# A change to a kernel

A Trainium2 kernel in raw Bass. Each change is traced through the code before it is run; then its result is given, and at the end why.

## The inputs

From the reference program:

~~~python
D_MODEL = 2048
BATCH = 1
SEQ = 256
DEPTH = 1
DEC_BATCH = 8
DEC_SEQ = 8
PAST_LEN = 256
PAGE_SIZE = 128
GLA_HEADS = 4
GLA_DK = 128
GLA_DV = 256
GLA_GATE_RANK = 16
GLA_TAU = 16.0
GLA_CHUNK = 64
GLA_WIDTH = GLA_HEADS * GLA_DV
NSA_HEADS = 16
NSA_KV = 4
NSA_GROUP = NSA_HEADS // NSA_KV
NSA_HD = 64
NSA_WIDTH = NSA_HEADS * NSA_HD
CMP_LEN = 32
CMP_STRIDE = 16
CMP_HIDDEN = 2 * NSA_HD
SEL_LEN = 64
SEL_TOPN = 16
WINDOW = 512
Q_BLOCK = 128
ROPE_THETA = 10000.0
MIX_WIDTH = GLA_WIDTH + NSA_WIDTH
D_FF = 5632
LN_EPS = 1e-5
ALPHA = (2.0 * DEPTH) ** 0.25
BETA = (8.0 * DEPTH) ** -0.25
NEG = -1e30
SPLIT_SIZES = (GLA_HEADS * GLA_DK, GLA_HEADS * GLA_DK, GLA_WIDTH, GLA_GATE_RANK, GLA_WIDTH,
               NSA_WIDTH, NSA_KV * NSA_HD, NSA_KV * NSA_HD, NSA_KV * NSA_HD, NSA_KV * NSA_HD,
               NSA_KV * NSA_HD, NSA_KV * NSA_HD, NSA_HEADS * 3)
IN_WIDTH = sum(SPLIT_SIZES)
SPLIT_POINTS = tuple(int(p) for p in np.cumsum(SPLIT_SIZES)[:-1])
~~~

The reference program's inputs, by name, type and shape:

~~~text
x_prompt: float32 [1, 256, 2048]
x_sample: float32 [8, 8, 2048]
cache_cmp_kv: float32 [1, 20, 128, 2, 4, 64]
cache_slc_kv: float32 [1, 20, 128, 2, 4, 64]
cache_win_kv: float32 [1, 8, 256, 2, 4, 64]
state_gla: float32 [1, 8, 4, 128, 256]
page_table: int32 [8, 2]
w_ffn1_in: float32 [1, 2048, 11264]
w_ffn1_out: float32 [1, 5632, 2048]
w_in: float32 [1, 2048, 5696]
w_gla_gate2: float32 [1, 16, 512]
b_gla_gate2: float32 [1, 512]
gla_norm_g: float32 [1, 256]
cmp_pos: float32 [1, 2, 32, 64]
cmp_w1: float32 [1, 2, 2048, 128]
cmp_w2: float32 [1, 2, 128, 64]
w_out: float32 [1, 2048, 2048]
w_ffn2_in: float32 [1, 2048, 11264]
w_ffn2_out: float32 [1, 5632, 2048]
ln_g: float32 [1, 3, 2048]
ln_b: float32 [1, 3, 2048]
~~~

## The kernel

This version passes the check below. Parts that the changes do not touch are left out, as marked.

~~~python
from contextlib import ExitStack
import numpy as np
import concourse.bass as bass
from concourse import mybir
from concourse.alu_op_type import AluOpType as ALU
ACT = mybir.ActivationFunctionType
F32 = mybir.dt.float32
F32R = mybir.dt.float32r
U8 = mybir.dt.uint8
I32 = mybir.dt.int32
AX = mybir.AxisListType
P = 128
D = 2048
KD = D // P
TP, NB, TS = 256, 8, 8
T = TP + NB * TS
PAST, PAGE = 256, 128
NPG = PAST // PAGE
# ... lines 19 to 22 left out
GH, DV = 4, 256
NH, KV, G, HD = 16, 4, 4, 64
CL, CS = 32, 16
NC = (TP - CL) // CS + 1
# ... lines 27 to 32 left out
NEG = -1e30
FLOOR = -5e29
LEVELS = 8
GW = PAST + 16
C_GA, C_GR, C_NQ, C_KV, C_NG = 2048, 2064, 3088, 4112, 5648
T_GQ, T_GK, T_GV, T_GR, T_NQ, T_KV, NT = 0, 4, 8, 16, 24, 32, 44
T_OG = 0
K_ID, K_MEAN, K_RMS, K_ROT, K_COS, K_SIN = 0, 128, 256, 384, 512, 832
K_RESET, K_CAUSAL, K_CMP, K_NEW, K_SEQ = 1152, 1472, 1984, 2016, 2064
# ... lines 42 to 62 left out
    for qt in range(2):
# ... lines 64 to 95 left out
        L = Layer()
        L.nc, L.A, L.O, L.ctx = nc, A, O, ctx
        L.scope = ctx
        def sem(name):
            return ctx.enter_context(nc.semaphore(name))
        def sb(name, shape, dt=F32, scope=None):
            return (scope or ctx).enter_context(nc.sbuf_tensor(name, shape, dt))
        L.sem, L.sb = sem, sb
        L.bank = [ctx.enter_context(nc.psum_tensor(f"bank{i}", [P, 512], F32)) for i in range(8)]
        L.cst = sb("cst", [P, K_ALL])
        L.lvl = sb("lvl", [P, LEVELS, T], U8)
        L.ln_g = sb("ln_g", [P, 3, KD])
        L.ln_b = sb("ln_b", [P, 3, KD])
        L.xT = sb("xT", [P, KD, T])
        L.raw = [sb(f"raw{a}", [P, KD * P]) for a in range(2)]
        L.proj = sb("proj", [P, NT, T])
        L.gate = sb("gate", [P, T])
        L.loaded = [sem(f"loaded{a}") for a in range(2)]
        L.mixw_loaded = [sem(f"mixw_loaded{a}") for a in range(2)]
        L.hi = [sem(f"hi{a}") for a in range(2)]
        L.split = [sem(f"split{a}") for a in range(2)]
        L.multiplied = [sem(f"multiplied{a}") for a in range(2)]
        L.taken = [sem(f"taken{a}") for a in range(2)]
        L.added = [sem(f"added{a}") for a in range(2)]
        L.hidden_made = sem("hidden_made")
        L.cst_loaded = sem("cst_loaded")
        L.stored = sem("stored")
        L.n_stored = 0
        L.q = 0
        L.q_own = 0
        L.y = 0
        L.h = 0
# ... lines 128 to 134 left out
            L.kv_tok = sb("kv_tok", [P, 3, 12 * P], scope=mixing)
# ... lines 136 to 141 left out
                L.k_cmp = sb("k_cmp", [P, NB + 1, 2, 16], scope=s)
                L.v_small = sb("v_small", [16, 3, NB + 1, 256], scope=s)
# ... lines 144 to 156 left out
    L.operands = ExitStack()
    L.xh = L.sb("xh_" + when, [P, KD, T], F32R, L.operands)
    L.xl = L.sb("xl_" + when, [P, KD, T], F32R, L.operands)
    L.wh = [L.sb(f"wh{a}_{when}", [P, KD * P], F32R, L.operands) for a in range(2)]
    L.wl = [L.sb(f"wl{a}_{when}", [P, KD * P], F32R, L.operands) for a in range(2)]
def load_inputs(L):
    nc, A, bank = L.nc, L.A, L.bank
    scope = ExitStack()
    with scope:
        x_tok = L.proj[:].rearrange("p k t -> p (k t)")[:, 0:3 * D].rearrange("p (t d) -> p t d", t=3)
        x_loaded, turned, hi_made, bank_free = (
            L.sem("x_loaded"), L.sem("x_turned"), L.sem("x_hi_made"), L.sem("x_bank_free"))
        levels = L.proj[:, 24:32].bitcast(I32)
        levels_loaded = L.sem("levels_loaded")
        ident = L.cst[:, K_ID:K_ID + P]
# ... lines 172 to 219 left out
def multiply_unit(L, pe, q, a, nk, moving, first_wait=None):
# ... lines 221 to 230 left out
        last = pe.matmul(out, L.wl[a][:, w], hi[:, k], start=False, stop=(k == nk - 1))
# ... lines 232 to 251 left out
    scope = ExitStack()
# ... lines 253 to 354 left out
def layer_norm(L, n):
    nc, bank, xT = L.nc, L.bank, L.xT
    last = n == 2
    mean_ready, centred, squared, summed, root, scaled, shifted, hi_made, lo_made, kept, warm = (
        L.sem(f"ln{n}_{s}") for s in ("mean", "centred", "squared", "summed", "root", "scaled",
                                     "shifted", "hi", "lo", "kept", "warm"))
    ones = L.cst[:, K_MEAN:K_MEAN + P]
    scope = ExitStack()
    with scope:
        sq, z, work = L.proj[:, 0:4], L.proj[:, 4:8], L.proj[:, 8:11]
        with nc.Block() as block:
# ... lines 366 to 375 left out
            def _(act):
# ... lines 377 to 382 left out
                for k in range(KD):
# ... lines 384 to 388 left out
                    act.activation(out, xT[:, k], ACT.Identity, scale=L.ln_g[:, n, k:k + 1],
                                   bias=L.ln_b[:, n, k:k + 1]).then_inc(shifted, 1)
# ... lines 391 to 420 left out
def projection(L):
# ... lines 422 to 433 left out
    scope = ExitStack()
    with scope:
        w_small = L.sb("w_small", [P, KD, 80], scope=scope)
        cleared = L.sem("w_small_cleared")
        with nc.Block() as block:
# ... lines 439 to 468 left out
            def _(pe):
# ... lines 470 to 473 left out
                for k in range(KD):
                    mm = pe.matmul(L.bank[2][0:80, 0:T], w_small[:, k], L.xT[:, k],
# ... lines 476 to 491 left out
def turn_projection(L):
    nc, A, O, bank, proj = L.nc, L.A, L.O, L.bank, L.proj
    roped = [T_NQ + i for i in range(8)] + [T_KV + i for i in (0, 1, 4, 5, 8, 9)]
    NR = len(roped)
    ident = L.cst[:, K_ID:K_ID + P]
    rotated, by_cos, by_sin, rope_done = (L.sem("rope_" + s) for s in ("rotated", "cos", "sin", "done"))
    turned, turned_out = L.sem("turned"), L.sem("turned_out")
    L.kv_stored = L.sem("kv_stored")
    jobs = [("v", t, n) for t in range(3) for n in range(2)] + \
           [("kv", t, n) for t in range(3) for n in range(3)] + [("g", t, 0) for t in range(3)]
    with ExitStack() as scope:
        xc = L.sb("rope_xc", [P, 2, T], scope=scope)
        xs = L.sb("rope_xs", [P, 2, T], scope=scope)
        with nc.Block() as block:
            @block.tensor
            def _(pe):
# ... lines 508 to 512 left out
                for i, (what, t, n) in enumerate(jobs):
# ... lines 514 to 519 left out
                    if what == "g":
                        mm = pe.transpose(b[0:rows, 0:48], L.gate[0:48, t * P:t * P + rows],
                                          ident[0:48, 0:48])
                    else:
                        base = (T_GV if what == "v" else T_KV) + 4 * n
                        for j in range(4):
                            mm = pe.transpose(b[0:rows, j * P:(j + 1) * P],
# ... lines 527 to 558 left out
            def _(sp):
# ... lines 560 to 563 left out
                for t in range(3):
                    for n, what in enumerate(("cmp", "slc", "win")):
                        sp.wait_ge(turned_out, 6 + 3 * t + n + 1)
                        if t < 2:
                            dst = O[what + "_p"][0, 0, t * P:(t + 1) * P].rearrange("r s k d -> r (s k d)")
                            src = L.kv_tok[:, t, n * 512:(n + 1) * 512]
# ... lines 570 to 582 left out
        self.eng, self.sem, self.n = eng, sem, 0
# ... lines 584 to 588 left out
def gla(L, s):
    nc, A, O, bank, proj = L.nc, L.A, L.O, L.bank, L.proj
# ... lines 591 to 604 left out
    ident = L.cst[:, K_ID:K_ID + P]
# ... lines 606 to 649 left out
    diff, made_e, made_q, made_k, scored, merged = (L.sem("gla_lv_" + x) for x in
                                                    ("diff", "e", "q", "k", "scored", "merged"))
    made_abs = L.sem("gla_lv_abs")
    with nc.Block() as block:
        @block.vector
        def _(dve):
            dve.memset(att, 0.0).then_inc(merged, 1)
            for lv in range(LEVELS + 1):
                if lv > 0:
                    S = 1 << lv
# ... lines 660 to 707 left out
        def _(pe):
            for lv in range(LEVELS + 1):
# ... lines 710 to 713 left out
                for h in range(GH):
# ... lines 715 to 718 left out
                    if lv == LEVELS:
                        mm = pe.matmul(b[:, 0:P], kl[:, h, 0:P], ql[:, h, P:TP], start=True, stop=True)
                    else:
                        for t in range(3 if lv <= 3 else 2):
                            rows = P if t < 2 else NS
                            c = slice(t * P, t * P + rows)
                            mm = pe.matmul(b[0:rows, c], kl[:, h, c], ql[:, h, c], start=True, stop=True)
                    mm.then_inc(scored, 1)
    decayed, eb_made, q_in, k_out, turned, k_tok_made, o_ready, o_taken = (
# ... lines 728 to 741 left out
    with nc.Block() as block:
# ... lines 743 to 777 left out
        def _(act):
# ... lines 779 to 789 left out
            for i in range(2):
                act.wait_ge(sp_ready, i + 1)
                act.activation(s_prompt[:, 2 * i:2 * i + 2], bank[i][:].rearrange("p (h v) -> p h v", h=2),
                               ACT.Copy).then_inc(sp_taken, 1)
# ... lines 794 to 796 left out
        def _(sp):
# ... lines 798 to 806 left out
            sp.wait_ge(st_made, GH * NB)
            sp.dma_start(O["gla_s"][0, NB - 1].rearrange("h k v -> k h v"), s_new[(NB - 1) % 2]
                         ).then_inc(st_out[(NB - 1) % 2], 16)
# ... lines 810 to 812 left out
            for i in range(2):
                sp.wait_ge(st_out[i], 16 * NB // 2)
            sp.wait_ge(L.stored, 16 * L.n_stored)
        @block.tensor
        def _(pe):
            pe.wait_ge(k_out, 1)
            for t in range(3):
                rows = P if t < 2 else NS
                for h in range(GH):
                    mm = pe.transpose(bank[t][0:rows, h * P:(h + 1) * P], KL[:, h, t * P:t * P + rows], ident)
                mm.then_inc(turned, 1)
# ... lines 824 to 839 left out
            for b in range(NB):
                pe.wait_ge(st_in[b % 2], 16 * (b // 2 + 1))
                for n in range(2 * GH):
                    h, c = n // 2, n % 2
                    at = (b * 2 * GH + n) * TS
# ... lines 845 to 854 left out
            for h in range(GH):
                for t in range(2):
                    mm = pe.matmul(bank[h // 2][:, (h % 2) * DV:(h % 2 + 1) * DV],
                                   k_tok[:, t, h * P:(h + 1) * P], L.v_gla[:, t, h * DV:(h + 1) * DV],
                                   start=(t == 0), stop=(t == 1))
                if h % 2:
                    mm.then_inc(sp_ready, 1)
            pe.wait_ge(squared, 1)
            pe.wait_ge(st_made, GH * NB)
            for h in range(GH):
                for c in range(2):
                    mm = pe.matmul(ms_bank[h][:, 0:T], L.cst[:, K_RMS:K_RMS + P], sq[:, 2 * h + c],
                                   start=(c == 0), stop=(c == 1))
            mm.then_inc(ms_ready, 1)
    v, r, t = QL, KL, att
    nd, na, silu = L.sem("gla_n_dve"), L.sem("gla_n_root"), L.sem("gla_n_silu")
    with nc.Block() as block:
        @block.scalar
        def _(act):
            act.wait_ge(nd, GH)
            act.activation(t, v, ACT.Sqrt).then_inc(na, 1)
            act.activation(sq[:], proj[:, T_GR:T_GR + 2 * GH], ACT.Silu).then_inc(silu, 1)
        @block.vector
        def _(dve):
# ... lines 879 to 890 left out
            for n in range(2 * GH):
                ch(dve.tensor_tensor(og[:, n], og[:, n], r[:, n // 2], ALU.mult))
            ch.settle()
            dve.wait_ge(silu, 1)
            for n in range(2 * GH):
                ch(dve.scalar_tensor_tensor(out=proj[:, T_OG + n], in0=og[:, n], scalar=norm_g[:, n % 2:n % 2 + 1],
                                            in1=sq[:, n], op0=ALU.mult, op1=ALU.mult))
            ch.settle()
def compress(L, s):
    nc, A, O, bank = L.nc, L.A, L.O, L.bank
    NQ = NB + 1
    LT = CL // 2
    ident = L.cst[:, K_ID:K_ID + P]
    rows = [L.sb(f"cmp_rows{i}", [P, 2, KV, 2, HD], scope=s) for i in range(2)]
    R = [L.sb(f"cmp_turned{n}", [P, NQ, KV, P], scope=s) for n in range(2)]
    w1 = [L.raw[n][:].rearrange("p (l m) -> p l m", m=P) for n in range(2)]
    w2 = L.sb("cmp_w2", [P, 2, HD], scope=s)
    pos = L.sb("cmp_pos_rows", [32, P], scope=s)
    posT = L.sb("cmp_pos_cols", [P, 32], scope=s)
    bias = L.sb("cmp_bias", [P, 2], scope=s)
    hid = [L.sb(f"cmp_hid{n}", [P, NQ, KV, NC], scope=s) for n in range(2)]
    table = L.sb("table", [1, NB * NPG], I32, scope=s)
    scratch = nc.dram_tensor("gate_scratch", [NB * TS, 48], F32, kind="Internal").ap()
    w_in, table_in, gate_out, small_in = (L.sem("cmp_" + x) for x in ("w", "table", "gate", "small"))
    rows_in = [L.sem(f"cmp_rows_in{i}") for i in range(2)]
    taken = [L.sem(f"cmp_taken{n}") for n in range(2)]
    turned, cleared, pos_turned, pos_taken, biased, bias_taken, hidden, acted, k_ready, v_ready, done = (
        L.sem("cmp_" + x) for x in ("turned", "cleared", "pos_turned", "pos_taken", "biased",
                                    "bias_taken", "hidden", "acted", "k", "v", "done"))
    with nc.Block() as block:
        @block.sync
        def _(sp):
            sp.dma_start(table[:], A["page_table"].rearrange("b p -> (b p)").unsqueeze(0)).then_inc(table_in, 16)
            sp.dma_start(pos[:], A["cmp_pos"][0].rearrange("s (l a) d -> (s l) (a d)", a=2)).then_inc(w_in, 16)
            for n in range(2):
                sp.dma_start(w1[n], A["cmp_w1"][0, n].rearrange("(l p) m -> p l m", p=P)).then_inc(w_in, 16)
                sp.dma_start(w2[:, n], A["cmp_w2"][0, n]).then_inc(w_in, 16)
            sp.dma_start(scratch, L.gate_tok[0:64, 2]).then_inc(gate_out, 16)
            sp.wait_ge(table_in, 16)
            for b in range(NQ):
                if b >= 2:
                    sp.wait_ge(turned, 2 * (b - 1))
                for g in range(NPG):
                    dst = rows[b % 2][g * 64:(g + 1) * 64].rearrange("m s k a d -> m (s k) a d")
                    if b < NB:
                        page = sp.value_load(table[0:1, b * NPG + g:b * NPG + g + 1], min_val=0,
                                             max_val=A["cache_cmp_kv"].shape[1] - 1)
                        src = A["cache_cmp_kv"][0, bass.ds(page, 1)].rearrange(
                            "o (m a) s k d -> (o m) a (s k) d", a=2)
                    else:
                        src = O["cmp_p"][0, 0, g * PAGE:(g + 1) * PAGE].rearrange("(m a) s k d -> m a (s k) d", a=2)
                    for r in range(2):
                        sp.dma_start(dst[:, :, r], src[:, r]).then_inc(rows_in[b % 2], 16)
            sp.wait_ge(cleared, 2)
            sp.wait_ge(gate_out, 16)
            for b in range(NB):
                for g, what in ((0, "slc_s"), (1, "win_s")):
                    src = O[what][0, b, (PAST - TS if g else 0):(PAST if g else TS), 1]
                    sp.dma_start(L.v_small[8:16, g, b], src.rearrange("t k d -> t (k d)")
                                 ).then_inc(small_in, 16)
            with nc.allow_non_contiguous_dma(reason="gates by (head, token)"):
                for h in range(NH):
                    sp.dma_start(L.gate_rows[h * TS:(h + 1) * TS],
                                 scratch[:, 3 * h:3 * h + 3].rearrange("(b t) r -> t b r", t=TS)
                                 ).then_inc(small_in, 16)
            sp.wait_ge(small_in, 16 * (2 * NB + NH))
        @block.tensor
        def _(pe):
            pe.wait_ge(w_in, 16 * 5)
            pe.transpose(bank[6][:, 0:32], pos[:], ident[0:32, 0:32]).then_inc(pos_turned, 1)
            pe.wait_ge(pos_taken, 1)
            for n in range(2):
                for l in range(LT):
                    mm = pe.matmul(bank[7][:, n:n + 1], w1[n][:, l], posT[:, n * LT + l:n * LT + l + 1],
                                   start=(l == 0), stop=(l == LT - 1))
            mm.then_inc(biased, 1)
            for b in range(NQ):
                pe.wait_ge(rows_in[b % 2], 32 * NPG * (b // 2 + 1))
                for n in range(2):
                    if b >= 1:
                        pe.wait_ge(taken[n], b)
                    for kv in range(KV):
                        mm = pe.transpose(bank[n][:, kv * P:(kv + 1) * P], rows[b % 2][:, n, kv].rearrange("p a d -> p (a d)"), ident)
                    mm.then_inc(turned, 1)
            for n in range(2):
                pe.wait_ge(taken[n], NQ)
            for n in range(2):
                for l in range(LT):
                    pe.matmul(bank[2 + n][:, 0:NB * KV * NC], w1[n][:, l],
                              R[n][:, 0:NB, :, l:l + 8 * (NC - 1) + 1:8].rearrange("p b k n -> p (b k) n"),
                              start=(l == 0), stop=(l == LT - 1))
                for l in range(LT):
                    mm = pe.matmul(bank[4 + n][:, 0:KV * NC], w1[n][:, l],
                                   R[n][:, NB, :, l:l + 8 * (NC - 1) + 1:8], start=(l == 0), stop=(l == LT - 1))
                mm.then_inc(hidden, 1)
            pe.wait_ge(acted, 2)
            for a in range(2):
                mm = pe.matmul(bank[0][a * HD:(a + 1) * HD, 0:NQ * 2 * NC], w2[:, 0],
                               hid[0][:, :, a:KV:2, :].rearrange("p b k n -> p b k n"), start=True, stop=True)
            mm.then_inc(k_ready, 1)
            pe.wait_ge(acted, 4)
            for b in range(NQ):
                if b >= 2:
                    pe.wait_ge(done, b)
                for kv in range(KV):
                    mm = pe.matmul(bank[6 + b % 2][0:NC, kv * HD:(kv + 1) * HD], hid[1][:, b, kv],
                                   w2[:, 1], start=True, stop=True)
                mm.then_inc(v_ready, 1)
        @block.scalar
        def _(act):
            act.wait_ge(pos_turned, 1)
            act.activation(posT[:], bank[6][:, 0:32], ACT.Copy).then_inc(pos_taken, 1)
            for i in range(0, 2 * NQ, 2):
                act.wait_ge(turned, i + 1)
                act.activation(R[0][:, i // 2].rearrange("p k m -> p (k m)"), bank[0][:], ACT.Copy
                               ).then_inc(taken[0], 1)
            act.wait_ge(bias_taken, 1)
            for n in range(2):
                act.wait_ge(hidden, n + 1)
                act.activation(hid[n][:, 0:NB].rearrange("p b k n -> p (b k n)"), bank[2 + n][:, 0:NB * KV * NC],
                               ACT.Gelu_apprx_tanh, bias=bias[:, n:n + 1]).then_inc(acted, 1)
                act.activation(hid[n][:, NB].rearrange("p k n -> p (k n)"), bank[4 + n][:, 0:KV * NC],
                               ACT.Gelu_apprx_tanh, bias=bias[:, n:n + 1]).then_inc(acted, 1)
        @block.vector
        def _(dve):
            dve.memset(L.k_cmp[:], 0.0).then_inc(cleared, 1)
            dve.memset(L.v_small[:], 0.0).then_inc(cleared, 1)
            dve.wait_ge(biased, 1)
            dve.tensor_copy(bias[:], bank[7][:, 0:2]).then_inc(bias_taken, 1)
            for i in range(1, 2 * NQ, 2):
                dve.wait_ge(turned, i + 1)
                dve.tensor_copy(R[1][:, i // 2].rearrange("p k m -> p (k m)"), bank[1][:]).then_inc(taken[1], 1)
            dve.wait_ge(k_ready, 1)
            dve.wait_ge(cleared, 2)
            dve.tensor_copy(L.k_cmp[:, :, :, 0:NC],
                            bank[0][:, 0:NQ * 2 * NC].rearrange("p (b k n) -> p b k n", b=NQ, k=2)
                            ).then_inc(done, 1)
            for b in range(NQ):
                dve.wait_ge(v_ready, b + 1)
                dve.tensor_copy(L.v_small[0:NC, 2, b], bank[6 + b % 2][0:NC, 0:256]).then_inc(done, 1)
def attention(L, s):
# ... lines 1032 to 1161 stand in the diff
                dve.reciprocal(st[:, 4], st[:, 3]).then_inc(summed, 1)
                dve.wait_ge(summed, 3 * i + 2)
                if i < NP_:
                    p, a, g, qt = items[i]
                    h = (2 * p + a) * G + g
                    gt = L.gate_tok[:, qt, 3 * h:3 * h + 3]
                else:
# ... lines 1169 to 1264 stand in the diff
    gla_rows = w[0:1024].rearrange("(k p) n -> p k n", p=P)
    nsa_rows = w[1024:2048].rearrange("(h a g d) n -> a d h g n", h=2, a=2, g=G)
    q0, y0 = L.q, L.y
    hi_made, lo_made = L.sem("mix_hi"), L.sem("mix_lo")
    NP = KD // 2
    scope = ExitStack()
    with scope:
        part = [L.proj[:, T_GR + a] for a in range(2)]
        with nc.Block() as block:
            @block.sync
            def _(sp):
                with sp.Fori(0, NP) as n:
                    for a in range(2):
                        sp.wait_ge(L.split[a], n + (q0 + 1))
                        cols = bass.ds(n * (2 * P) + a * P, P)
                        raw = L.raw[a][:].rearrange("p (k n) -> p k n", n=P)
                        sp.dma_start(raw[:, 0:8], gla_rows[:, :, cols]).then_inc(L.mixw_loaded[a], 16)
                        for h in range(2):
                            for half in range(2):
                                sp.dma_start(raw[half * HD:(half + 1) * HD, 8 + 4 * h:12 + 4 * h],
                                             nsa_rows[half, :, h, :, cols]).then_inc(L.mixw_loaded[a], 16)
            @block.scalar
            def _(act):
                for k in range(KD):
                    act.activation(L.xh[:, k], mix_tile(L, k), ACT.Copy).then_inc(hi_made, 1)
                with act.Fori(0, NP) as n:
                    take_parts(L, act, part, n + q0, n + y0, 1.0)
            @block.vector
            def _(dve):
                for k in range(KD):
                    dve.wait_ge(hi_made, k + 1)
                    dve.tensor_tensor(L.xl[:, k], mix_tile(L, k), L.xh[:, k].bitcast(F32), ALU.subtract
                                      ).then_inc(lo_made, 1)
                with dve.Fori(0, NP) as n:
                    split_pair(L, dve, n + q0, L.mixw_loaded, 5 * 16, n, KD)
            @block.tensor
            def _(pe):
                pe.wait_ge(lo_made, KD)
                with pe.Fori(0, NP) as n:
                    for a in range(2):
                        multiply_unit(L, pe, n + q0, a, KD, (L.xh, L.xl))
            @block.gpsimd
            def _(pool):
                with pool.Fori(0, NP) as n:
# ... lines 1309 to 1311 left out
def mix_tile(L, k):
    return L.proj[:, T_OG + k] if k < 8 else L.proj[:, T_NQ + k - 8]
def write_outputs(L):
    nc, O, bank = L.nc, L.O, L.bank
    turned, taken = L.sem("y_turned"), L.sem("y_taken")
    y_out = [L.sem(f"y_out{i}") for i in range(2)]
    ident = L.cst[:, K_ID:K_ID + P]
    with ExitStack() as scope:
        y = [L.sb(f"y{i}", [P, D], scope=scope) for i in range(2)]
        with nc.Block() as block:
            @block.tensor
            def _(pe):
                for t in range(3):
                    rows = P if t < 2 else T - TP
                    for c in range(4):
                        i = 4 * t + c
                        if i >= 4:
                            pe.wait_ge(taken, i - 3)
                        for j in range(4):
                            mm = pe.transpose(bank[i % 4][0:rows, j * P:(j + 1) * P],
                                              L.xT[:, 4 * c + j, t * P:t * P + rows], ident)
                        mm.then_inc(turned, 1)
            @block.scalar
            def _(act):
                for t in range(3):
                    rows = P if t < 2 else T - TP
                    for c in range(4):
                        i = 4 * t + c
                        act.wait_ge(turned, i + 1)
                        if t == 2:
                            act.wait_ge(y_out[0], 16)
                        act.activation(y[t % 2][0:rows, c * 512:(c + 1) * 512], bank[i % 4][0:rows, :],
                                       ACT.Copy).then_inc(taken, 1)
            @block.sync
            def _(sp):
                for t in range(3):
                    sp.wait_ge(taken, 4 * t + 4)
# ... lines 1349 to 1356 left out
_INS = ["x_prompt", "x_sample", "cache_cmp_kv", "cache_slc_kv", "cache_win_kv", "state_gla", "page_table",
        "w_ffn1_in", "w_ffn1_out", "w_in", "w_gla_gate2", "b_gla_gate2", "gla_norm_g", "cmp_pos", "cmp_w1",
        "cmp_w2", "w_out", "w_ffn2_in", "w_ffn2_out", "ln_g", "ln_b"]
_OUTS = [("y_p", (1, TP, D)), ("y_s", (NB, TS, D)),
         ("cmp_p", (1, 1, TP, 2, KV, HD)), ("slc_p", (1, 1, TP, 2, KV, HD)), ("win_p", (1, 1, PAST, 2, KV, HD)),
         ("gla_p", (1, 1, GH, P, DV)),
         ("cmp_s", (1, NB, TS, 2, KV, HD)), ("slc_s", (1, NB, TS, 2, KV, HD)), ("win_s", (1, NB, PAST, 2, KV, HD)),
         ("gla_s", (1, NB, GH, P, DV))]
def kernel(**inputs):
# ... lines 1366 to 1370 left out
    A = {n: nc.dram_tensor("in_" + n, a.shape, mybir.dt.from_np(a.dtype), kind="ExternalInput").ap()
         for n, a in arrays.items()}
    O = {n: nc.dram_tensor("out_" + n, shape, F32, kind="ExternalOutput").ap() for n, shape in _OUTS}
    build(nc, A, O)
    r = run_bass_kernel_spmd(nc, [{"in_" + n: a for n, a in arrays.items()}], core_ids=[0])
    return tuple(r.results[0]["out_" + n] for n, _ in _OUTS)
~~~

## The check

Each version is built for the chip and then run in the instruction-level simulator with its race detector on. The run must end, and the outputs must be finite and agree with the reference within bounds. A version can fail by a data race, a semaphore race, a deadlock, NaN or inf, wrong values, a read of memory that it has not written, or a refusal by the build. The simulator fills memory that was never written with NaN and refuses most reads of bytes that still belong to an earlier tile.

## Change 1, to the kernel above

~~~diff
--- before.py
+++ after.py
@@ -1032,130 +1032,145 @@
     nc, A, O, bank, proj = L.nc, L.A, L.O, L.bank, L.proj
     mix = proj[:, T_NQ:T_NQ + 8]
     ident = L.cst[:, K_ID:K_ID + P]
-    S = [L.sb(f"scores{i}", [P, 3, GW], scope=s) for i in range(2)]
-    PR = [L.sb(f"probs{i}", [P, 3, GW], scope=s) for i in range(2)]
+    S = [L.sb(f"scores{i}", [P, 2, GW], scope=s) for i in range(2)]
+    S_cmp = [L.sb(f"scores_cmp{i}", [P, 16], scope=s) for i in range(2)]
+    PR = [L.sb(f"probs{i}", [P, 2, GW], scope=s) for i in range(3)]
+    PR_cmp = [L.sb(f"probs_cmp{i}", [P, 16], scope=s) for i in range(3)]
     PT = [L.sb(f"probs_turned{i}", [P, 7, P], scope=s) for i in range(2)]
-    stat = [L.sb(f"stat{i}", [P, 5, 3], scope=s) for i in range(2)]
-    past = [L.sb(f"past{i}", [P, 2, NPG, 512], scope=s) for i in range(2)]
+    stat = [L.sb(f"stat{i}", [P, 5, 3], scope=s) for i in range(3)]
+    past = [L.sb(f"past{i}", [P, 2, NPG, 512], scope=s) for i in range(3)]
     KT = [L.sb(f"past_k{i}", [P, 2, 2, PAST], scope=s) for i in range(2)]
     table = L.sb("table2", [1, NB * NPG], I32, scope=s)
-    q_s = L.sb("q_sample", [P, 2, NB, G * TS], scope=s)
-    items = [(p, a, g, qt) for p in range(2) for g in range(G) for qt in range(2) for a in range(2)]
+    q_s = L.sb("q_sample", [P, 2, NB, 2, G * TS], scope=s)
+    items = [(p, a, g, qt) for qt in range(2) for p in range(2) for g in range(G) for a in range(2)]
     NP_, NI = len(items), len(items) + NB
+    turns = []
+    for i in range(NI):
+        if i + 2 >= NP_ and i + 2 < NI:
+            turns.append(-1 - (i + 2 - NP_))
+        turns.append(i)
+    turn_no = {x: n for n, x in enumerate(turns)}
     table_in = L.sem("att_table")
-    past_in = [L.sem(f"past_in{i}") for i in range(2)]
-    k_turned, k_taken, scored, masked, maxed, exped, summed, weighed, turned, taken, out_ready, out_taken, filled = (
-        L.sem("att_" + x) for x in ("k_turned", "k_taken", "scored", "masked", "maxed", "exped", "summed",
-                                    "weighed", "turned", "taken", "out_ready", "out_taken", "filled"))
+    past_in = [L.sem(f"past_in{i}") for i in range(3)]
+    scored, masked, maxed, exped, summed, weighed, turned, taken, out_ready, out_taken, filled = (
+        L.sem("att_" + x) for x in ("scored", "masked", "maxed", "exped", "summed", "weighed", "turned",
+                                    "taken", "out_ready", "out_taken", "filled"))
+    def width(i):
+        return GW if i >= NP_ else (items[i][3] + 1) * P
     with nc.Block() as block:
         @block.sync
         def _(sp):
             sp.dma_start(table[:], A["page_table"].rearrange("b p -> (b p)").unsqueeze(0)).then_inc(table_in, 16)
             sp.wait_ge(table_in, 16)
             for b in range(NB):
-                if b >= 2:
-                    sp.wait_ge(out_ready, NP_ + b - 1)
+                if b >= 3:
+                    sp.wait_ge(out_ready, NP_ + b - 2)
                 for g in range(NPG):
                     page = sp.value_load(table[0:1, b * NPG + g:b * NPG + g + 1], min_val=0,
                                          max_val=A["cache_slc_kv"].shape[1] - 1)
-                    sp.dma_start(past[b % 2][:, 0, g],
+                    sp.dma_start(past[b % 3][:, 0, g],
                                  A["cache_slc_kv"][0, bass.ds(page, 1)].rearrange("o r s k d -> (o r) (s k d)")
-                                 ).then_inc(past_in[b % 2], 16)
-                    sp.dma_start(past[b % 2][:, 1, g],
+                                 ).then_inc(past_in[b % 3], 16)
+                    sp.dma_start(past[b % 3][:, 1, g],
                                  A["cache_win_kv"][0, b, g * P:(g + 1) * P].rearrange("r s k d -> r (s k d)")
-                                 ).then_inc(past_in[b % 2], 16)
+                                 ).then_inc(past_in[b % 3], 16)
         @block.tensor
         def _(pe):
             def scores(i):
-                if i >= 1:
-                    pe.wait_ge(masked, 2 * i)
+                if i >= 2:
+                    pe.wait_ge(masked, 2 * (i - 1))
+                main, small = bank[i % 2], bank[2 + i % 2]
                 if i < NP_:
                     p, a, g, qt = items[i]
+                    w = width(i)
                     r = slice(a * HD, (a + 1) * HD)
                     qT = proj[r, T_NQ + 4 * p + g, qt * P:(qt + 1) * P]
                     for n in range(2):
-                        pe.matmul(bank[0][:, n * 256:(n + 1) * 256], qT, proj[r, T_KV + 4 + 4 * n + p, 0:TP],
+                        pe.matmul(main[:, n * w:(n + 1) * w], qT, proj[r, T_KV + 4 + 4 * n + p, 0:w],
                                   start=True, stop=True)
-                    pe.matmul(bank[1][:, 32:48], qT, L.k_cmp[r, NB, p], start=True, stop=True).then_inc(scored, 1)
+                    pe.matmul(small[:, 32:48], qT, L.k_cmp[r, NB, p], start=True, stop=True).then_inc(scored, 1)
                     return
                 b = i - NP_
-                pe.wait_ge(k_taken, 2 * b + 2)
-                pe.wait_ge(filled, 4)
+                pe.wait_ge(taken, 2 * turn_no[-1 - b] + 2)
+                pe.wait_ge(filled, 6)
                 c = TP + b * TS
-                for kv in range(KV):
-                    p, a = kv // 2, kv % 2
-                    r = slice(a * HD, (a + 1) * HD)
-                    o = slice(32 * kv, 32 * kv + 32)
-                    qT = q_s[r, p, b]
+                for p in range(2):
+                    o = slice(64 * p, 64 * p + 64)
+                    qT = q_s[:, p, b].rearrange("p a c -> p (a c)")
                     for n in range(2):
-                        pe.matmul(bank[0][o, n * 256:(n + 1) * 256], qT, KT[b % 2][r, n, p], start=True, stop=True)
-                        pe.matmul(bank[1][o, 16 * n:16 * n + 16], qT, proj[r, T_KV + 4 + 4 * n + p, c - TS:c + TS],
+                        pe.matmul(main[o, n * 256:(n + 1) * 256], qT, KT[b % 2][:, n, p], start=True, stop=True)
+                        pe.matmul(small[o, 16 * n:16 * n + 16], qT, proj[:, T_KV + 4 + 4 * n + p, c - TS:c + TS],
                                   start=True, stop=True)
-                    mm = pe.matmul(bank[1][o, 32:48], qT, L.k_cmp[r, b, p], start=True, stop=True)
+                    mm = pe.matmul(small[o, 32:48], qT, L.k_cmp[:, b, p], start=True, stop=True)
                 mm.then_inc(scored, 1)
-            def turn_keys(b):
+            def turn(x):
+                if turn_no[x]:
+                    pe.wait_ge(taken, 2 * turn_no[x])
+                if x < 0:
+                    b = -1 - x
+                    pe.wait_ge(past_in[b % 3], 64 * (b // 3 + 1))
+                    for n in range(2):
+                        for p in range(2):
+                            for g in range(NPG):
+                                mm = pe.transpose(bank[4 + n][:, p * PAST + g * P:p * PAST + (g + 1) * P],
+                                                  past[b % 3][:, n, g, p * P:(p + 1) * P], ident)
+                    mm.then_inc(turned, 1)
+                    return
+                pe.wait_ge(weighed, x + 1)
+                w = PR[x % 3]
+                chunks = min(width(x), PAST) // P
                 for n in range(2):
-                    if 2 * b + n >= 2:
-                        pe.wait_ge(k_taken, 2 * b + n - 1)
-                    if n == 0:
-                        pe.wait_ge(past_in[b % 2], 64 * (b // 2 + 1))
-                    for p in range(2):
-                        for g in range(NPG):
-                            mm = pe.transpose(bank[6 + n][:, p * PAST + g * P:p * PAST + (g + 1) * P],
-                                              past[b % 2][:, n, g, p * P:(p + 1) * P], ident)
-                    mm.then_inc(k_turned, 1)
-            def turn_probs(i):
-                pe.wait_ge(weighed, i + 1)
-                if i >= 1:
-                    pe.wait_ge(taken, 2 * i)
-                w = PR[i % 2]
-                for n in range(2):
-                    for g in range(2):
-                        pe.transpose(bank[2][:, (2 * n + g) * P:(2 * n + g + 1) * P],
+                    for g in range(chunks):
+                        pe.transpose(bank[4][:, (chunks * n + g) * P:(chunks * n + g + 1) * P],
                                      w[:, n, g * P:(g + 1) * P], ident)
-                for n in range(3) if i >= NP_ else [2]:
-                    mm = pe.transpose(bank[3][0:16, n * P:(n + 1) * P], w[:, n, PAST:GW], ident)
-                mm.then_inc(turned, 1)
+                if x >= NP_:
+                    for n in range(2):
+                        pe.transpose(bank[5][0:16, n * P:(n + 1) * P], w[:, n, PAST:GW], ident)
+                pe.transpose(bank[5][0:16, 2 * P:3 * P], PR_cmp[x % 3][:], ident).then_inc(turned, 1)
             def outputs(i):
-                pe.wait_ge(taken, 2 * i + 2)
+                pe.wait_ge(taken, 2 * turn_no[i] + 2)
                 if i >= 2:
                     pe.wait_ge(out_taken, i - 1)
                 pt = PT[i % 2]
+                o_bank = bank[6 + i % 2]
+                if i < NP_:
+                    p, a, g, qt = items[i]
+                    kv = 2 * p + a
+                    o = o_bank[a * HD:(a + 1) * HD, 0:P]
+                    chunks = width(i) // P
+                    for n in range(2):
+                        for c in range(chunks):
+                            at = (3 + 2 * n) * 256 + kv * HD
+                            pe.matmul(o, L.kv_tok[:, c, at:at + HD], pt[:, chunks * n + c],
+                                      start=(n == 0 and c == 0), stop=False)
+                    pe.matmul(o, L.v_small[:, 2, NB, kv * HD:(kv + 1) * HD], pt[0:16, 6],
+                              start=False, stop=True).then_inc(out_ready, 1)
+                    return
                 b = i - NP_
-                o_bank = bank[4 + i % 2]
-                for kv in range(KV) if b >= 0 else [2 * items[i][0] + items[i][1]]:
-                    p, a = kv // 2, kv % 2
-                    r = slice(a * HD, (a + 1) * HD)
-                    if b < 0:
-                        o, cols = o_bank[r, 0:P], slice(0, P)
-                        v = [L.kv_tok[:, g, (3 + 2 * n) * 256 + kv * HD:(3 + 2 * n) * 256 + (kv + 1) * HD]
-                             for n in range(2) for g in range(2)]
-                    else:
-                        o, cols = o_bank[r, p * 32:p * 32 + 32], slice(32 * kv, 32 * kv + 32)
-                        v = [past[b % 2][:, n, g, 256 + kv * HD:256 + (kv + 1) * HD]
-                             for n in range(2) for g in range(2)]
-                    for c in range(4):
-                        pe.matmul(o, v[c], pt[:, c, cols], start=(c == 0), stop=False)
-                    for n in range(3) if b >= 0 else [2]:
-                        mm = pe.matmul(o, L.v_small[:, n, b if b >= 0 else NB, kv * HD:(kv + 1) * HD],
-                                       pt[0:16, 4 + n, cols], start=False, stop=(n == 2))
+                for p in range(2):
+                    o, q = o_bank[:, p * 64:(p + 1) * 64], slice(64 * p, 64 * p + 64)
+                    for n in range(2):
+                        for c in range(2):
+                            pe.matmul(o, past[b % 3][:, n, c, 256 + p * P:256 + (p + 1) * P], pt[:, 2 * n + c, q],
+                                      start=(n == 0 and c == 0), stop=False)
+                    for n in range(3):
+                        mm = pe.matmul(o, L.v_small[:, n, b, p * P:(p + 1) * P], pt[0:16, 4 + n, q],
+                                       start=False, stop=(n == 2))
                 mm.then_inc(out_ready, 1)
-            for i in range(NI + 1):
+            for i in range(NI + 3):
                 if i < NI:
-                    if i >= NP_:
-                        turn_keys(i - NP_)
                     scores(i)
-                if i >= 1:
-                    turn_probs(i - 1)
-                    outputs(i - 1)
+                if 2 <= i < NI + 2:
+                    k = turn_no[i - 2]
+                    if k and turns[k - 1] < 0:
+                        turn(turns[k - 1])
+                    turn(i - 2)
+                if i >= 3:
+                    outputs(i - 3)
         @block.vector
         def _(dve):
-            def keys(b):
-                dve.wait_ge(k_turned, 2 * b + 2)
-                dve.wait_ge(k_taken, 2 * b + 1)
-                dve.tensor_copy(KT[b % 2][:, 1].rearrange("p a k -> p (a k)"), bank[7][:]).then_inc(k_taken, 1)
             def weigh(i):
-                st = stat[i % 2]
+                st, w, wc = stat[i % 3], PR[i % 3], PR_cmp[i % 3]
                 dve.wait_ge(exped, 3 * i + 3)
                 dve.tensor_scalar(st[:, 3], st[:, 2], 0.5, None, ALU.max).then_inc(summed, 1)
                 dve.wait_ge(summed, 3 * i + 1)
@@ -1169,96 +1184,114 @@
                     gt = L.gate_rows[:, i - NP_]
                 dve.tensor_tensor(st[:, 3], st[:, 4], gt, ALU.mult).then_inc(summed, 1)
                 dve.wait_ge(summed, 3 * i + 3)
-                w = PR[i % 2]
-                dve.tensor_scalar(w[:, 0], w[:, 0], st[:, 3, 1:2], None, ALU.mult)
-                dve.tensor_scalar(w[:, 1], w[:, 1], st[:, 3, 2:3], None, ALU.mult)
-                dve.tensor_scalar(w[:, 2, PAST:GW], w[:, 2, PAST:GW], st[:, 3, 0:1], None, ALU.mult
-                                  ).then_inc(weighed, 1)
-            for t in S:
-                dve.memset(t[:], NEG).then_inc(filled, 1)
+                wd = width(i)
+                dve.tensor_scalar(w[:, 0, 0:wd], w[:, 0, 0:wd], st[:, 3, 1:2], None, ALU.mult)
+                dve.tensor_scalar(w[:, 1, 0:wd], w[:, 1, 0:wd], st[:, 3, 2:3], None, ALU.mult)
+                dve.tensor_scalar(wc[:], wc[:], st[:, 3, 0:1], None, ALU.mult).then_inc(weighed, 1)
+            def take_scores(i):
+                sc, scc, st = S[i % 2], S_cmp[i % 2], stat[i % 3]
+                main, small = bank[i % 2], bank[2 + i % 2]
+                dve.wait_ge(scored, i + 1)
+                if i >= 2:
+                    dve.wait_ge(exped, 3 * (i - 1))
+                wd = width(i)
+                if i < NP_:
+                    qt = items[i][3]
+                    m = L.cst[:, K_CAUSAL + qt * TP:K_CAUSAL + qt * TP + wd].unsqueeze(1).to_broadcast([P, 2, wd])
+                    dve.tensor_tensor(sc[:, :, 0:wd], main[:, 0:2 * wd].rearrange("p (n k) -> p n k", n=2), m,
+                                      ALU.add).then_inc(masked, 1)
+                    dve.tensor_tensor(scc[:], small[:, 32:48], L.cst[:, K_CMP + 16 * qt:K_CMP + 16 * qt + 16],
+                                      ALU.add).then_inc(masked, 1)
+                else:
+                    new = L.cst[:, K_NEW:K_NEW + 32].rearrange("p (n k) -> p n k", n=2)
+                    dve.tensor_copy(sc[:, :, 0:PAST], main[:].rearrange("p (n k) -> p n k", n=2))
+                    dve.tensor_tensor(sc[:, :, PAST:GW], small[:, 0:32].rearrange("p (n k) -> p n k", n=2), new,
+                                      ALU.add).then_inc(masked, 1)
+                    dve.tensor_tensor(scc[:], small[:, 32:48], L.cst[:, K_NEW + 32:K_NEW + 48], ALU.add
+                                      ).then_inc(masked, 1)
+                dve.wait_ge(masked, 2 * i + 2)
+                dve.tensor_reduce(st[:, 0, 1:3], sc[:, :, 0:wd], AX.X, ALU.max).then_inc(maxed, 1)
+                dve.tensor_reduce(st[:, 0, 0:1], scc[:], AX.X, ALU.max).then_inc(maxed, 1)
+                dve.wait_ge(maxed, 3 * i + 2)
+                dve.tensor_scalar(st[:, 1], st[:, 0], FLOOR, -(HD ** -0.5), ALU.max, ALU.mult
+                                  ).then_inc(maxed, 1)
+            for i in range(2):
+                take_scores(i)
+                if i == 1:
+                    weigh(0)
+            dve.memset(q_s[:], 0.0).then_inc(filled, 1)
+            dve.wait_ge(filled, 1)
             for p in range(2):
-                dve.tensor_copy(q_s[:, p].rearrange("p b (g t) -> p g b t", t=TS),
-                                proj[:, T_NQ + 4 * p:T_NQ + 4 * p + 4, TP:T].rearrange("p g (b t) -> p g b t", t=TS)
-                                ).then_inc(filled, 1)
-            dve.wait_ge(filled, 2)
-            for i in range(NI + 1):
+                for a in range(2):
+                    r = slice(a * HD, (a + 1) * HD)
+                    for g in range(G):
+                        last = dve.tensor_copy(
+                            q_s[r, p, :, a, g * TS:(g + 1) * TS],
+                            proj[r, T_NQ + 4 * p + g, TP:T].rearrange("p (b t) -> p b t", t=TS))
+                    last.then_inc(filled, 1)
+            dve.sem_inc(filled, 1)
+            for i in range(2, NI + 1):
                 if i < NI:
-                    sc, st = S[i % 2], stat[i % 2]
-                    if i >= NP_:
-                        keys(i - NP_)
-                    dve.wait_ge(scored, i + 1)
-                    if i >= 2:
-                        dve.wait_ge(exped, 3 * (i - 1))
-                    if i < NP_:
-                        qt = items[i][3]
-                        m = L.cst[:, K_CAUSAL + qt * TP:K_CAUSAL + (qt + 1) * TP]
-                        m = m.unsqueeze(1).to_broadcast([P, 2, TP])
-                        dve.tensor_tensor(sc[:, 0:2, 0:PAST], bank[0][:].rearrange("p (n k) -> p n k", n=2), m,
-                                          ALU.add).then_inc(masked, 1)
-                        dve.tensor_tensor(sc[:, 2, PAST:GW], bank[1][:, 32:48],
-                                          L.cst[:, K_CMP + 16 * qt:K_CMP + 16 * qt + 16], ALU.add
-                                          ).then_inc(masked, 1)
-                    else:
-                        dve.tensor_copy(sc[:, 0:2, 0:PAST], bank[0][:].rearrange("p (n k) -> p n k", n=2)
-                                        ).then_inc(masked, 1)
-                        dve.tensor_tensor(sc[:, :, PAST:GW], bank[1][:, 0:48].rearrange("p (n k) -> p n k", n=3),
-                                          L.cst[:, K_NEW:K_NEW + 48].rearrange("p (n k) -> p n k", n=3), ALU.add
-                                          ).then_inc(masked, 1)
-                    dve.wait_ge(masked, 2 * i + 2)
-                    if i >= 2:
-                        dve.wait_ge(weighed, i - 1)
-                    dve.tensor_reduce(st[:, 0, 1:3], sc[:, 0:2], AX.X, ALU.max).then_inc(maxed, 1)
-                    dve.tensor_reduce(st[:, 0, 0:1], sc[:, 2, PAST:GW], AX.X, ALU.max).then_inc(maxed, 1)
-                    dve.wait_ge(maxed, 3 * i + 2)
-                    dve.tensor_scalar(st[:, 1], st[:, 0], FLOOR, -(HD ** -0.5), ALU.max, ALU.mult
-                                      ).then_inc(maxed, 1)
-                if i >= 1:
-                    weigh(i - 1)
+                    take_scores(i)
+                weigh(i - 1)
         @block.scalar
         def _(act):
-            def take(i):
-                act.wait_ge(turned, i + 1)
-                if i >= 2:
-                    act.wait_ge(out_ready, i - 1)
-                act.activation(PT[i % 2][:, 0:4], bank[2][:].rearrange("p (n k) -> p n k", n=4), ACT.Copy
+            def exps(i):
+                act.wait_ge(maxed, 3 * i + 3)
+                if i >= 3:
+                    act.wait_ge(turned, turn_no[i - 3] + 1)
+                sc, scc, w, wc, st = S[i % 2], S_cmp[i % 2], PR[i % 3], PR_cmp[i % 3], stat[i % 3]
+                sl, wd = HD ** -0.5, width(i)
+                for n in range(2):
+                    act.activation(w[:, n, 0:wd], sc[:, n, 0:wd], ACT.Exp, scale=sl, bias=st[:, 1, n + 1:n + 2],
+                                   accum_out=st[:, 2, n + 1:n + 2]).then_inc(exped, 1)
+                act.activation(wc[:], scc[:], ACT.Exp, scale=sl, bias=st[:, 1, 0:1],
+                               accum_out=st[:, 2, 0:1]).then_inc(exped, 1)
+            def take(x):
+                act.wait_ge(turned, turn_no[x] + 1)
+                if x < 0:
+                    b = -1 - x
+                    if b >= 2:
+                        act.wait_ge(scored, NP_ + b - 1)
+                    for n in range(2):
+                        act.activation(KT[b % 2][:, n].rearrange("p a k -> p (a k)"), bank[4 + n][:], ACT.Copy
+                                       ).then_inc(taken, 1)
+                    return
+                if x >= 2:
+                    act.wait_ge(out_ready, x - 1)
+                m = 2 * min(width(x), PAST) // P
+                act.activation(PT[x % 2][:, 0:m], bank[4][:, 0:m * P].rearrange("p (n k) -> p n k", n=m), ACT.Copy
                                ).then_inc(taken, 1)
-                n = 0 if i >= NP_ else 2
-                act.activation(PT[i % 2][0:16, 4 + n:7], bank[3][0:16, n * P:3 * P].rearrange("p (n k) -> p n k", k=P),
+                n = 0 if x >= NP_ else 2
+                act.activation(PT[x % 2][0:16, 4 + n:7], bank[5][0:16, n * P:3 * P].rearrange("p (n k) -> p n k", k=P),
                                ACT.Copy).then_inc(taken, 1)
             def out(i):
                 act.wait_ge(out_ready, i + 1)
-                o = bank[4 + i % 2]
+                o = bank[6 + i % 2]
                 if i < NP_:
                     p, a, g, qt = items[i]
                     r = slice(a * HD, (a + 1) * HD)
                     act.activation(mix[r, 4 * p + g, qt * P:(qt + 1) * P], o[r, 0:P], ACT.Copy
                                    ).then_inc(out_taken, 1)
-                else:
-                    c = TP + (i - NP_) * TS
-                    act.activation(mix[:, :, c:c + TS], o[:, 0:64].rearrange("p (g t) -> p g t", t=TS),
-                                   ACT.Copy).then_inc(out_taken, 1)
-            for i in range(NI + 2):
+                    return
+                c = TP + (i - NP_) * TS
+                for p in range(2):
+                    for a in range(2):
+                        r = slice(a * HD, (a + 1) * HD)
+                        at = p * 64 + a * 32
+                        last = act.activation(mix[r, 4 * p:4 * p + 4, c:c + TS],
+                                              o[r, at:at + 32].rearrange("p (g t) -> p g t", t=TS), ACT.Copy)
+                last.then_inc(out_taken, 1)
+            for i in range(NI + 3):
                 if i < NI:
-                    if i >= NP_:
-                        b = i - NP_
-                        act.wait_ge(k_turned, 2 * b + 1)
-                        if b >= 1:
-                            act.wait_ge(k_taken, 2 * b)
-                        act.activation(KT[b % 2][:, 0].rearrange("p a k -> p (a k)"), bank[6][:], ACT.Copy
-                                       ).then_inc(k_taken, 1)
-                    act.wait_ge(maxed, 3 * i + 3)
-                    if i >= 2:
-                        act.wait_ge(turned, i - 1)
-                    sc, w, st = S[i % 2], PR[i % 2], stat[i % 2]
-                    sl = HD ** -0.5
-                    for n in range(2):
-                        act.activation(w[:, n], sc[:, n], ACT.Exp, scale=sl, bias=st[:, 1, n + 1:n + 2],
-                                       accum_out=st[:, 2, n + 1:n + 2]).then_inc(exped, 1)
-                    act.activation(w[:, 2, PAST:GW], sc[:, 2, PAST:GW], ACT.Exp, scale=sl, bias=st[:, 1, 0:1],
-                                   accum_out=st[:, 2, 0:1]).then_inc(exped, 1)
-                if 1 <= i <= NI:
-                    take(i - 1)
-                    out(i - 1)
+                    exps(i)
+                if 2 <= i < NI + 2:
+                    k = turn_no[i - 2]
+                    if k and turns[k - 1] < 0:
+                        take(turns[k - 1])
+                    take(i - 2)
+                if i >= 3:
+                    out(i - 3)
 def mix_projection(L):
     nc = L.nc
     w = L.A["w_out"][0]
~~~

### Trace

1. The hunks, in the diff's order.
- Buffers: `S` goes from 3 rows to 2 and `S_cmp` is new. `PR`, `PR_cmp`, `stat` and `past` have three slots. `q_s` grows to `[P, 2, NB, 2, 32]`.
- Order: `items` puts `qt` outermost. `turns` and `turn_no` number key turns (negative) and probability turns together. `k_turned` and `k_taken` are gone. `width(i)` is 128, 256 or 272.
- sync: `past[b % 3]`, with wait `out_ready >= NP_ + b - 2`.
- tensor: scores go to banks 0/1 and 2/3, all turns to banks 4 and 5, outputs to banks 6/7. The loop is `range(NI + 3)`, with `turn(i - 2)` and `outputs(i - 3)`.
- vector: `take_scores`, narrowed `weigh`, the zeroed `q_s` fill and `sem_inc(filled, 1)`. The `S` memsets and the wait on `weighed` are removed.
- scalar: `exps`, `take(x)`, and `out` with a diagonal extraction for samples.

2. Can narrowed `S` expose unwritten bytes? Item 0 has qt 0, so wd = 128. Scores write `main[:, 0:128]` and `main[:, 128:256]`. The add writes `sc[:, :, 0:128]`, and the reduce and exps read exactly that. At item 16, wd is 256 and all of that range is written. For a sample, `tensor_copy` fills 0:256 and the add fills 256:272, so the reduce over 272 is covered. `scc[:]` is written whole. The missing `NEG` fill is therefore harmless. The dropped upper key block for qt 0 was wholly causal-masked, so its exponentials were zero.

3. Score banks. `scores(i)` waits `masked >= 2 * (i - 1)`. Item i-2 raises it to 2(i-2)+2, the same number. At i = 2 that is 2, from item 0. `S[i % 2]` is refilled after `exped >= 3 * (i - 1)`, which is the last exp of i-2. Both match.

4. `PR[i % 3]` and `stat[i % 3]`. `exps(3)` waits `turned >= turn_no[0] + 1` = 1. The PE's `turn(0)` itself waited `weighed >= 1`, so `weigh(0)` has read both buffers. `take_scores(3)` writes only rows 0 and 1 of `stat[0]`. Their last reader is exps(0), covered by `exped >= 6`; `weigh` uses rows 2 to 4. The removed `weighed` wait is not needed for these bytes.

5. `PT[x % 2]`: `take(2)` waits `out_ready >= 1`, from `outputs(0)`, which the PE issues in trip 3. `turn(2)` comes in trip 4, so there is no cycle. `outputs(2)` waits `out_taken >= 1`, which frees bank 6. In trip 3 the PE runs scores(3), turn(1), outputs(0), while scalar runs exps(3), take(1), out(0). Each partner comes earlier or in the same trip in a compatible order. Prompt steady state moves.

6. `filled`: the memset gives 1, four `last` copies give 5, and `sem_inc` gives 6. The PE waits for 6, which is every increment there is, so an early sequencer increment cannot satisfy it alone. The vector's own wait for 1 precedes the others. The wait counts correctly.

7. Sample arithmetic. `q_s` columns 0:32 are nonzero only on rows 0:64, and columns 32:64 only on rows 64:128. A 128-row contraction into rows 64p + 32a + c is then the score of head 2p+a. Outputs put both heads' values on 128 rows, and `out` takes columns `p * 64 + a * 32` on rows `r`, the matching diagonal block. The groups for p = 0 and 1 in one bank run one after another, so `start` clearing the bank's bits loses no sum: the PSUM page says only bits are cleared, not data. Operand starts are 0 or 64.

8. Now the turn numbering, by hand. NP_ = 32 and NI = 40. For list index i = 0 to 29 no key turn is added, so `turn_no[29]` = 29. At i = 30, `i + 2 >= NP_` holds: -1 is appended, then 30. So `turn_no[-1]` = 30 and `turn_no[30]` = 31. At i = 31: -2 is 32 and 31 is 33. At i = 37: -8 is 44 and 37 is 45. The last are 38 at 46 and 39 at 47.

9. When does the PE issue key turn -1? It calls `turn(turns[k - 1])` with `k = turn_no[i - 2]`. In trip 31, k = turn_no[29] = 29 and `turns[28]` = 28, not negative, so only `turn(29)` is issued. In trip 32, k = turn_no[30] = 31 and `turns[30]` = -1, so `turn(-1)` is issued there, but after `scores(32)`, the first statement of the trip.

10. What does `scores(32)` wait for? b = 0, so `pe.wait_ge(taken, 2 * turn_no[-1 - b] + 2)` is `taken >= 62`. Each `take` adds 2. Through trip 31 the PE has issued turns 0 to 29, so `taken` can reach at most 60. The missing 2 come only from `take(-1)`, which waits `turned >= turn_no[-1] + 1` = 31. `turned` stands at 30 until the PE issues `turn(-1)`, which is later in its own stream than the blocked wait.

11. Can anything else raise `taken` or release this? Only `take` increments it, and on scalar trip 32 begins with exps(32), which waits `maxed >= 99`. That needs vector `take_scores(32)`, which waits `scored >= 33`, raised by `scores(32)` itself. Scalar is therefore stuck before take(-1) too. Matmul reordering does not help: the tensor page allows only LDWEIGHTS to be pulled ahead, and a wait in the stream holds what follows. The sync engine fills `past` 0 to 2 and then waits `out_ready >= 33`, also unmet. Every schedule stops here.

12. Remaining places. `past[b % 3]` counts 64 per use, matching `64 * (b // 3 + 1)`. Bank 4/5 reuse is covered by `taken >= 2 * turn_no[x]`. For space, `past` adds 8192 bytes and `q_s` 2048, while `S` with `S_cmp` returns 2048. `K_ALL` and several allocations are in left-out lines, so the total cannot be formed and a refusal stays a small possibility.

13. Weighing: prompt items 0 to 31 show no race or stale read. The first sample's scores need keys that the same engine turns only afterwards, a certain cycle at `taken` 60 of 62. The forecast is a deadlock at item 32, with lack of SBUF space the remote alternative.

Verdict before the run: it deadlocks (chance of passing: 2 in 100).

### Result

The version deadlocked.

~~~text
DeadlockException: Deadlock detected!
simulate(): machine quiescent with 5 timeline(s) still parked — deadlock:
  Core 0: DVE waits for PE, PE waits for ACT, ACT waits for DVE.
  The program has branches, so an instruction said to be still to come may never run.
  Core 0: DVE is stuck at I-5111 (EventSemaphore, just before kernel.py:1207): att_scored (Sem207) is 32 and must be >= 33. PE I-4086 (Matmult, kernel.py:1104) would add 1, but comes 10 instructions after I-4076, where PE is stuck; 7 more instructions would add to it.
  Core 0: PE is stuck at I-4076 (EventSemaphore, just before kernel.py:1101): att_taken (Sem214) is 60 and must be >= 62. ACT I-5621 (Activation, kernel.py:1257) would add 1, but comes 4 instructions after I-5616, where ACT is stuck; 35 more instructions would add to it.
  Core 0: ACT is stuck at I-5616 (EventSemaphore, just before kernel.py:1246): att_maxed (Sem209) is 96 and must be >= 99. DVE I-5116 (TensorReduce, kernel.py:1213) would add 1, but comes 4 instructions after I-5111, where DVE is stuck; 23 more instructions would add to it.
  Core 0: PL is stuck at I-5784 (EventSemaphore): barrier_Pool_Activation_PE_DVE_SP_gather (Sem96) is 0 and must be >= 4. SP I-5781 (Drain, just after kernel.py:1074) would add 1, but comes 61 instructions after I-3447, where SP is stuck; 23 more instructions would add to it.
  Core 0: SP is stuck at I-3447 (TensorLoad, kernel.py:1069): att_out_ready (Sem215) is 29 and must be >= 33. PE I-4110 (Matmult, kernel.py:1146) would add 1, but comes 31 instructions after I-4076, where PE is stuck; 10 more instructions would add to it.
~~~

## Trying a fix

Steps 9 to 11 found it: PE stops at att_taken 60 of 62 before `scores(32)`, DVE at att_scored 32 of 33, ACT at att_maxed 96 of 99. Key turns and takes must come first, after `outputs(i - 3)`: block 3's reload needs `out_ready` 33 from `outputs(32)`.

~~~diff
--- before.py
+++ after.py
@@ -1159,13 +1159,12 @@
                 mm.then_inc(out_ready, 1)
             for i in range(NI + 3):
+                if i >= 3:
+                    outputs(i - 3)
+                if NP_ <= i < NI:
+                    turn(NP_ - 1 - i)
                 if i < NI:
                     scores(i)
                 if 2 <= i < NI + 2:
-                    k = turn_no[i - 2]
-                    if k and turns[k - 1] < 0:
-                        turn(turns[k - 1])
                     turn(i - 2)
-                if i >= 3:
-                    outputs(i - 3)
         @block.vector
         def _(dve):
@@ -1284,10 +1283,9 @@
                 last.then_inc(out_taken, 1)
             for i in range(NI + 3):
+                if NP_ <= i < NI:
+                    take(NP_ - 1 - i)
                 if i < NI:
                     exps(i)
                 if 2 <= i < NI + 2:
-                    k = turn_no[i - 2]
-                    if k and turns[k - 1] < 0:
-                        take(turns[k - 1])
                     take(i - 2)
                 if i >= 3:
~~~

In trip 32 `turn(-1)` and `take(-1)` now precede `scores(32)` and `exps(32)`, so `taken` reaches 62. The issue order still matches `turn_no`, and no buffer grows. In trip 35 `outputs(32)` raises `out_ready` to 33 before `turn(-4)` waits for the reloaded `past[0]`. The sample path, which the deadlock hid, remains the main risk; its counts, ranges and diagonal blocks agree on recounting, so a pass is likely. Chance of passing: 87 in 100.

The patched version passed the check.

The run confirms that all three streams now finish, samples included, and that no second cycle is left; the patched version was not run on a chip. The patch cures the fault: each sample's key turn stands directly before its scores, and from b = 3 the refill waits for the `outputs(i - 3)` that the PE now issues just ahead of the key turn. Of "must come first, after `outputs(i - 3)`", the first part holds for every sample. The second part is needed only from b = 3, where one of the three `past` slots is first reused; more slots would allow another order.

## Why change 1 failed

An engine's stream runs in order, so a wait must not depend on work placed later in the same stream. The code's own waits give the rule. Before the change `turn_keys(i - NP_)` preceded `scores(i)`, and scalar and vector each copied half of the keys, scalar before its wait on `maxed` and vector before its wait on `scored`. A chip would hang too: the skill page on debugging hangs names unsatisfiable semaphore waits as a cause.

The trace in hindsight. The forecast was right. Step 10 decided it; steps 8, 9 and 11 supply the numbering and the closed ring. Step 12 left a gap: it matched the `past` counts but did not ask when the refill is allowed. In the failing version `turn(-4)` comes in trip 35 before `outputs(32)`, which the fourth fill needs: a second cycle, never reached because the first stops earlier. The patched version puts `outputs(32)` first. Step 2's "wholly causal-masked" rests on left-out constants. The failing run settles step 12's doubt about a build refusal, since the version ran, but it compared no output values and reached no sample's scores. The patched version's pass supports steps 2 and 7 on values and found no race in the sample work.

To carry over. When a software pipeline is reordered, write out the first trip of the new phase on each engine and check that every wait's producer can run without anything placed later in the waiting engine's stream. Do the same for the trip where a buffer slot is first reused.
